# A change to a kernel

A Trainium2 kernel in raw Bass. Each change is traced through the code before it is run; then its result is given, and at the end why.

## The inputs

From the reference program:

~~~python
D_MODEL = 2048
BATCH = 1
SEQ = 256
DEPTH = 1
HEAD_DIM = 64
N_HEADS_SWA = 16
N_KV_SWA = 2
N_HEADS_FOX = 16
WINDOW = 128
BLOCK = 128
D_FF = 5632
CONV_WIDTH = 3
EPS = 1e-6
D_SWA = N_HEADS_SWA * HEAD_DIM
D_KV_SWA = N_KV_SWA * HEAD_DIM
D_FOX = N_HEADS_FOX * HEAD_DIM
D_MIX = D_SWA + D_FOX
D_IN = D_SWA + 2 * D_KV_SWA + 3 * D_FOX + N_HEADS_FOX
CTX_LEN = 256
GRID_W = 64
N_Q_HEADS = D_MODEL // (2 * HEAD_DIM)
N_KV_HEADS = N_Q_HEADS // 4
ATTN_WIDTH = N_Q_HEADS * HEAD_DIM
KV_WIDTH = N_KV_HEADS * HEAD_DIM
POOL_WINDOWS = (2, 4, 8, 16)
POOL_GROUPS = len(POOL_WINDOWS)
POOL_WIDTH = D_MODEL - ATTN_WIDTH
POOL_GROUP_DIM = POOL_WIDTH // POOL_GROUPS
MIX_WIDTH = ATTN_WIDTH + POOL_WIDTH
IN_WIDTH = ATTN_WIDTH + 2 * KV_WIDTH + POOL_WIDTH
D_FF_2 = 4 * D_MODEL
ROPE_BASE = 10000.0
N_MOD = 6
NEG_INF = -1e30
_drawn_inputs = setup_inputs
def setup_inputs(seed=0):
    out = dict(first_inputs(seed))
    for name, value in second_inputs(seed + 1).items():
        if name != "x":
            out[name + "_2"] = value
    return out
def setup_inputs(seed=0):
    import zlib
    import numpy as np
    out = dict(_drawn_inputs(seed))
    spreads = {}
    factors = {'conv_b': 3.515,
     'ctx_2': 6.005,
     'norm_attn_w_2': 8.0,
     'norm_mlp_w_2': 8.0,
     'b_ada_2': 2.928,
     'attn_sink_2': 8.0,
     'pool_scale_2': 4.858,
     'final_norm_w_2': 2.91}
    for name, (base, spread) in spreads.items():
        noise = np.random.default_rng([zlib.crc32(name.encode()), seed]).standard_normal(out[name].shape)
        drawn = base * np.exp(spread * noise) if base else spread * noise
        out[name] = __import__('jax').numpy.asarray(drawn.astype(out[name].dtype))
    for name, factor in factors.items():
        out[name] = (out[name] * factor).astype(out[name].dtype)
    return out
~~~

## The kernel

This version passes the check below. Parts that the changes do not touch are left out, as marked.

~~~python
from contextlib import ExitStack
import numpy as np
import concourse.bass as bass
from concourse import mybir
F32 = mybir.dt.float32
F32R = mybir.dt.float32r
ALU = mybir.AluOpType
ACT = mybir.ActivationFunctionType
AX_X = mybir.AxisListType.X
P = 128
TOK = 256
NB = TOK // P
D = 2048
KT = D // P
DH = 64
SCALE = DH ** -0.5
EPS = 1e-6
N = 512
# ... lines 19 to 21 left out
HEADS = 16
W_IN1 = 4368
QA, KA, VA, QB, KB, VB, FB = 0, 1024, 1152, 1280, 2304, 3328, 4352
FF1 = 5632
GV = N // 2
# ... lines 27 to 30 left out
Q2, K2, V2, U2 = 0, 1024, 1280, 1536
KV2 = 4
FF2 = 8192
GROUPS2 = 4
# ... lines 35 to 42 stand in the diff
C_ID, C_TRI, C_ONE, C_ALI, C_CAU, C_MASK, C_COS, C_SIN, C_END = 0, 128, 256, 384, 768, 1152, 2176, 2304, 2432
PHASES = [("in1", 9, 4), ("out1", 4, 4), ("up1a", 8, 4), ("down1a", 4, 4), ("up1b", 8, 4), ("down1b", 4, 4),
          ("up1c", 6, 4), ("down1c", 4, 3), ("in2", 5, 4), ("out2", 4, 4), ("mlp2", 32, 4)]
FIRST_LOAD, FIRST_EVAC = {}, {}
# ... lines 47 to 82 left out
def build(nc, a):
# ... lines 84 to 90 left out
    KB_ = 1024
# ... lines 92 to 98 left out
    region("ada", 24 * KB_)
    region("tmp", 18 * KB_)
    region("small", nc.sbuf_usable_end - top[0])
    small_at = [at["small"]]
    def place(name, shape, where, off=0, dt=F32):
        return nc.alloc_sbuf_tensor_at(name, shape, dt, offset=at[where] + off)
    def small(name, shape):
        t = nc.alloc_sbuf_tensor_at(name, shape, F32, offset=small_at[0])
        size = 4
        for n in shape[1:]:
            size *= n
        small_at[0] += (size + 31) // 32 * 32
        assert small_at[0] <= nc.sbuf_usable_end
        return t
# ... lines 113 to 115 left out
    h_hi = place("h_hi", [P, KT, TOK], "h", dt=F32R)
    h_lo = place("h_lo", [P, KT, TOK], "h", 16 * KB_, F32R)
    a_hi = place("a_hi", [P, KT, TOK], "act", dt=F32R)
    a_lo = place("a_lo", [P, KT, TOK], "act", 16 * KB_, F32R)
    y = place("y", [P, NB, D], "y")
    x = place("x", [P, NB, D], "x")
# ... lines 122 to 127 stand in the diff
    prod = place("prod", [P, 2, TOK], "tmp", 8 * KB_)
    row = place("row", [P, D], "tmp", 10 * KB_)
    p1 = place("p1", [P, NB, W_IN1], "act")
    sm1 = place("sm1", [P, 4, 3 * P], "y", 4 * KB_)
    pt1 = place("pt1", [P, 4, 3 * P], "y", 10 * KB_)
    slope_id = place("slope_id", [P, HEADS, P], "tmp")
    junk1 = place("junk1", [P, N], "tmp", 15 * KB_)
    assert 2 * W_IN1 * 4 <= (32 + 4) * KB_
    qk1 = place("qk1", [P, 26, TOK], "h")
    tab1 = place("tab1", [P, C_MASK - C_TRI], "h", 26 * KB_)
    cT = place("cT", [P, 3 * P], "h", 30 * KB_)
    TRI, ALI, CAU = 0, C_ALI - C_TRI, C_CAU - C_TRI
    slopes = 2.0 ** (-8.0 * np.arange(1, HEADS + 1) / HEADS)
    p2 = place("p2", [P, NB, W_IN2], "ada")
    c2 = place("c2", [P, NB, N], "ada", 20 * KB_)
    q2t = place("q2t", [P, 8, TOK], "y", 8 * KB_)
    k2t = place("k2t", [P, KV2, 2 * TOK], "act", 8 * KB_)
    sm2 = place("sm2", [P, 4, N], "act", 16 * KB_)
# ... lines 146 to 148 left out
    pool_w = place("pool_w", [P, 4, 2, PG], "h", 16 * KB_)
# ... lines 150 to 156 left out
    junk = place("junk", [P, N], "tmp", 8 * KB_)
    stage = place("stage", [P, 6, P], "y", 4 * KB_)
    ident = small("ident", [P, P])
    gains = small("gains", [P, 120])
    convw = small("convw", [P, 4, CTS])
    bada = small("bada", [P, 96])
    adac = small("adac", [P, 8, KT])
    silu = small("silu", [P, 2, KT])
    comb = small("comb", [P, KT])
    ones_col = small("ones_col", [P, 1])
    ones_again = small("ones_again", [P, 1])
    ssq = small("ssq", [P, 8])
    rstd = small("rstd", [P, 4])
    rstdx = small("rstdx", [P, NB])
    sq = small("sq", [P, NB, 4])
    mx = small("mx", [P, 4, 8])
    nm = small("nm", [P, 4, 8])
    rs = small("rs", [P, 4, 8])
    es = small("es", [P, 4, 8])
    sink1 = small("sink1", [P, HEADS])
    sink2 = small("sink2", [P, HEADS])
    nsink = small("nsink", [P, 2, HEADS])
    bforget = small("bforget", [P, HEADS])
# ... lines 180 to 186 stand in the diff
        return ctx.enter_context(nc.semaphore(name))
    x_in = [sem(f"x_in{g}") for g in range(4)]
    table_in, vec_in, vec2_in, misc_in = sem("table_in"), sem("vec_in"), sem("vec2_in"), sem("misc_in")
    raw_full = [sem(f"raw_full{i}") for i in range(4)]
    hi_ready, lo_ready, step_done = sem("hi_ready"), sem("lo_ready"), sem("step_done")
    bank_evac = sem("bank_evac")
    turned, up_read = sem("turned"), sem("up_read")
    base_ready, tap1, gelu_done, conv_used, a_first, a_ready = (
        sem("base_ready"), sem("tap1"), sem("gelu_done"), sem("conv_used"), sem("a_first"), sem("a_ready"))
    vec_turned, vec2_turned, cols_ready, cols2_ready, silu_e = (
        sem("vec_turned"), sem("vec2_turned"), sem("cols_ready"), sem("cols2_ready"), sem("silu_e"))
    ada_full = [sem("ada_full0"), sem("ada_full1")]
    ada_used, ada_summed, ada_col, ada_zero = sem("ada_used"), sem("ada_summed"), sem("ada_col"), sem("ada_zero")
    squared, mean_ready, root_ready, rstd_ready = sem("squared"), sem("mean_ready"), sem("root_ready"), sem("rstd_ready")
    xn_act, xn_dve, prep_turned, tmp_act, tmp_dve, prep_hi, h_ready = (
        sem("xn_act"), sem("xn_dve"), sem("prep_turned"), sem("tmp_act"), sem("tmp_dve"), sem("prep_hi"), sem("h_ready"))
    x_new = sem("x_new")
    vchain = sem("vchain")
    row_full, x_again, ctx_in, tab1_in, tab2_in, pool_in, final_in = (
        sem("row_full"), sem("x_again"), sem("ctx_in"), sem("tab1_in"), sem("tab2_in"), sem("pool_in"), sem("final_in"))
    y_zero, s_max = sem("y_zero"), sem("s_max")
    z_ready, e_ready, e1_ready, l_ready, lf_ready, c_done, c_ready = (
        sem("z_ready"), sem("e_ready"), sem("e1_ready"), sem("l_ready"), sem("lf_ready"), sem("c_done"), sem("c_ready"))
    slope_ready = sem("slope_ready")
    qk_turned, qk_act, qk_dve = sem("qk_turned"), sem("qk_act"), sem("qk_dve")
    s_ready, es_in, nm_ready, es_ready, p_ready, pt_turned, pt_ready, pt_used, o_evac = (
        sem("s_ready"), sem("es_in"), sem("nm_ready"), sem("es_ready"), sem("p_ready"), sem("pt_turned"),
        sem("pt_ready"), sem("pt_used"), sem("o_evac"))
    dup_ready, rope_done, pooled_mm, pooled_ev, mixed_mm, mixed_hi, mixed_lo = (
# ... lines 216 to 222 stand in the diff
    w_up1 = a["w_up"][0].rearrange("(t p) (two f) -> p t two f", p=P, two=2)
    w_in2, w_out2 = tiles(a["w_in_2"][0]), tiles(a["w_out_2"][0])
    w_up2, w_down2 = tiles(a["w_mlp_up_2"][0]), tiles(a["w_mlp_down_2"][0])
    w_ada = tiles(a["w_ada_2"][0])
# ... lines 227 to 229 left out
    PREP = {"in1": (0, 4), "out1": (4, 4), "up1": (8, 4), "in2": (12, 4), "ctx": (16, 4), "out2": (20, 2), "up2": (22, 4)}
# ... lines 231 to 238 left out
            if 1 <= t <= n:
                gain(t - 1)
            if t >= 2:
                fin(t - 2)
# ... lines 243 to 249 stand in the diff
    @block.sync
    def _(sp):
        for g in range(4):
            if g == 1:
                sp.wait_ge(vec_in, 16 * 9)
            sp.dma_start(x[:, :, g * N:g * N + N], tokens(a["x"])[:, :, g * N:g * N + N]).then_inc(x_in[g], 16)
        def load(l, src, d=0):
            if l >= 4:
                sp.wait_ge(lo_ready, 2 * l - 6 + 2 * d)
            for k in range(2):
                if len(src.shape) == 4:
                    dst, part = raw[:, l % 4, :, GV * k:GV * k + GV], src[:, :, k, :]
                else:
                    rows = slice(STEPK * k, STEPK * k + STEPK)
                    dst, part = raw[:, l % 4, rows, 0:src.shape[2]], src[:, rows, :]
                sp.dma_start(dst, part).then_inc(raw_full[l % 4], 16)
# ... lines 266 to 299 left out
        with sp.Fori(0, GROUPS2) as g:
            for c in range(4):
                chunk(l0 + 4 * c, w_up2, g * (4 * N) + c * N, g * 32)
            for c in range(4):
                for k in range(4):
                    load(l0 + 16 + 4 * c + k,
                         w_down2[:, bass.ds(g * KT + LOADK * k, LOADK), c * N:c * N + N], g * 32)
# ... lines 307 to 311 left out
    def _(pool):
# ... lines 313 to 315 left out
        pool.dma_start(stage[0:96, 5, :], a["b_ada_2"][0].rearrange("(t p) -> t p", p=P)).then_inc(vec2_in, 16)
        pool.wait_ge(x_in[3], 16)
        def ada(run):
            q, first, count = ADA_RUNS[run]
            part, n = ADA_ORDER[q][0], ADA_BASE[run]
# ... lines 321 to 327 stand in the diff
                tile(0, 0, None)
                tile(0, 1, None)
                with pool.Fori(1, count // 2) as t:
                    tile(t, 0, t * 2 - 1)
                    tile(t, 1, t * 2)
            else:
                with pool.Fori(0, count // 2) as t:
                    tile(t, 0, t * 2 + (n - 1))
                    tile(t, 1, t * 2 + n)
        def load_row(src):
            pool.dma_start(row[:], src.broadcast_to([P, D])).then_inc(row_full, 16)
        ada(0)
        pool.wait_ge(bank_evac, FIRST_EVAC["out1"])
        pool.dma_start(tab1[:], a["table"][:, C_TRI:C_MASK]).then_inc(tab1_in, 16)
        ada(1)
        pool.wait_ge(o_evac, 8)
        pool.wait_ge(squared, SQUARED["out1"])
        load_row(a["post_mix_g"])
        ada(2)
        pool.wait_ge(prep_turned, PREP["out1"][0] + 4)
        pool.dma_start(x[:], tokens(a["x"])).then_inc(x_again, 16)
# ... lines 349 to 361 stand in the diff
        pool.dma_start(tab2[:], a["table"][:, C_MASK:C_END]).then_inc(tab2_in, 16)
        pool.wait_ge(bank_evac, FIRST_EVAC["out2"])
        pool.dma_start(pool_a[:], a["pool_table"].rearrange("p b (g t) -> p b g t", g=4)).then_inc(pool_in, 16)
        pool.dma_start(pool_w[:], a["pool_w_2"][0].rearrange("g (c p) d -> p g c d", p=P)).then_inc(pool_in, 16)
        pool.wait_ge(g_stored, 16)
        pool.wait_ge(o_evac, 12)
        pool.wait_ge(mixed_lo, 8)
# ... lines 369 to 377 stand in the diff
        rows = [a["c_2"][0], a["c_ctx_2"], a["pre_mix_g"][0], a["grp_swa_g"][0], a["grp_fox_g"][0], a["pre_ffn_g"][0],
                a["norm_attn_w_2"][0], a["norm_mlp_w_2"][0], a["pool_scale_2"][0]]
        r0 = 0
        for v in rows:
# ... lines 382 to 385 left out
        act.dma_start(sink1[:], a["sinks"].broadcast_to([P, HEADS])).then_inc(misc_in, 16)
        act.dma_start(sink2[:], a["attn_sink_2"].broadcast_to([P, HEADS])).then_inc(misc_in, 16)
        act.dma_start(bforget[:], a["b_forget"].broadcast_to([P, HEADS])).then_inc(misc_in, 16)
# ... lines 389 to 404 left out
        def prep(name, gain, hi, shift=None, pre=None):
            n0, n = PREP[name]
            def scale(g):
# ... lines 408 to 410 left out
                for j in range(2):
                    k = 4 * g + j
                    out = (u_buf, conv)[g % 2][:].rearrange("p a b -> p (a b)")[:, TOK * j:TOK * j + TOK]
                    if gain is None:
                        ins = act.activation(out, tt(g % 2)[:, j, :], ACT.Copy)
                    elif shift is None:
                        ins = act.activation(out, tt(g % 2)[:, j, :], ACT.Copy, scale=gain[:, k:k + 1])
                    else:
                        ins = act.activation(out, tt(g % 2)[:, j, :], ACT.Identity, scale=gain[:, k:k + 1],
                                             bias=shift[:, k:k + 1])
                ins.then_inc(tmp_act, 1)
            def part(g):
# ... lines 423 to 438 left out
        def body(s, d=0, post=None, n=8):
            his(s + 3, 3, d)
            if post:
                post[0]()
            his(s + 6, 1, d)
            if post:
                post[1]()
            his(s + 7, n - 4, d)
# ... lines 447 to 462 left out
        s0 = 2 * FIRST_LOAD["in1"]
# ... lines 464 to 468 left out
        for h in range(HEADS):
            act.activation(slope_id[:, h, :], ident[:], ACT.Copy, scale=float(slopes[h] / SCALE)).then_inc(slope_ready, 1)
# ... lines 471 to 473 left out
        for b in range(NB):
            ins = act.activation(dup1[:, b], twice(p1[:, b, KA:KA + 2 * DH], 2), ACT.Copy)
        ins.then_inc(dup_ready, 1)
# ... lines 477 to 500 left out
        for n in range(2 * HEADS):
# ... lines 502 to 506 left out
            act.activation(pt1[:, n % 4, :], T[:, n % 2, 0:3 * P], ACT.Copy).then_inc(pt_ready, 1)
# ... lines 508 to 515 left out
        s0 = 2 * FIRST_LOAD["out1"]
# ... lines 517 to 531 left out
        def post1(u, tile, du=0, dt=0):
            def taps():
                act.wait_ge(turned, u + 1 + du)
                if u >= 1:
                    act.wait_ge(conv_used, u + du)
                for j in range(CK):
                    t = (tile + j) if j < 2 else (CT1 + tile + j - 2)
                    ins = act.activation(conv[:, j, :], tt(0)[:, j, :], ACT.Identity,
                                         scale=convw[:, 2, bass.ds(t + dt, 1)], bias=convw[:, 3, bass.ds(t + dt, 1)])
                ins.then_inc(base_ready, 1)
            def gelu():
                act.wait_ge(up_read, u + 1 + du)
                act.activation(conv[:, 0:2, :], conv[:, 0:2, :], ACT.Gelu_apprx_tanh).then_inc(gelu_done, 1)
            return taps, gelu
        tile = 0
        for g, n in zip("abc", UPS1):
            s0, u0 = 2 * FIRST_LOAD["up1" + g], UP0["up1" + g]
# ... lines 549 to 571 left out
        s0 = 2 * FIRST_LOAD["in2"]
# ... lines 573 to 579 left out
        for k, col in enumerate((0, N, K2, U2, U2 + N)):
            body(s0 + 8 * k, post=(turned_k, lambda: None) if k == 4 else None)
            evac(lambda b: p2[:, b, col:col + N], (0, 1, 0, 0, 1)[k], s=s0 + 8 * k + 8)
            if k == 2:
                evac(lambda b: c2[:, b, :], 1, s=s0 + 8 * k + 8)
                act.wait_ge(bank_evac, FIRST_EVAC["in2"] + 8)
                for b in range(NB):
                    ins = act.activation(dup2[:, NB + b], twice(c2[:, b, 0:KV2 * DH], KV2), ACT.Copy)
                ins.then_inc(dup_ready, 1)
# ... lines 589 to 609 left out
        for m in range(2 * HEADS):
# ... lines 611 to 614 left out
            act.activation(pt2[:, m % 4, :], T[:, m % 2, :], ACT.Copy).then_inc(pt_ready, 1)
# ... lines 616 to 620 left out
        s0 = 2 * FIRST_LOAD["out2"]
# ... lines 622 to 628 left out
        s0, u0 = 2 * FIRST_LOAD["mlp2"], UP0["mlp2"]
        def post2(u, du):
            def square():
                act.wait_ge(turned, u + 1 + du)
                act.wait_ge(a_ready, u + du)
                act.activation(conv[:], tt(0), ACT.Square).then_inc(up_read, 1)
            return square, lambda: None
        def group2(s, u, d, du, last=False):
            for c in range(4):
                body(s + 8 * c, d, post2(u + c - 1, du) if c else None)
                up_evac(c, s + 8 * c + 8, d, ACT.Relu)
            for c in range(4):
                body(s + 32 + 8 * c, d, None if c else post2(u + 3, du))
                if last and c:
                    new_squares("final")(c - 1)
            if last:
                new_squares("final")(3)
                root("final")
        with act.Fori(0, GROUPS2 - 1) as g:
            group2(s0, u0, g * 64, g * 4)
        group2(s0 + 64 * (GROUPS2 - 1), u0 + 4 * (GROUPS2 - 1), 0, 0, True)
    @block.vector
    def _(dve):
        chain = [0]
        def link(ins):
            chain[0] += 1
            ins.then_inc(vchain, 1)
            dve.wait_ge(vchain, chain[0])
# ... lines 657 to 665 left out
        def ada_op(run, k, d=0, dt=0):
            q, first, _ = ADA_RUNS[run]
            half, n = k % 2, ADA_BASE[run] + k
            dve.wait_ge(ada_full[half], 16 * (n // 2 + 1) + dt * 16)
# ... lines 670 to 676 stand in the diff
        def ada_zeros():
            dve.memset(ada_acc[:], 0.0).then_inc(ada_zero, 1)
        def ada_finish(q):
            dve.wait_ge(ada_summed, q + 1)
            part, bufs = ADA_ORDER[q]
            dve.tensor_tensor(adac[:, part, :], T[:, 3, 0:KT], bada[:, KT * part:KT * part + KT], ALU.add)
            if len(bufs) == 2:
                dve.tensor_tensor(adac[:, 6 + part, :], T[:, 3, KT:2 * KT], bada[:, KT * part:KT * part + KT], ALU.add)
            dve.memset(ones_again[:], 1.0).then_inc(ada_col, 1)
            if q in (1, 2, 3):
                ada_clear(q)
            dve.wait_ge(ada_col, q + 1)
        def ada_clear(q):
            dve.memset(ada_acc[:, 0:min(len(ADA_ORDER[q][1]), 2)], 0.0).then_inc(ada_zero, 1)
            dve.wait_ge(ada_zero, q + 2)
        def root(name, dst, width=D, w=NB):
            k = STAT[name]
            dve.wait_ge(squared, SQUARED[name])
            link(dve.tensor_reduce(ssq[:, 0:w], sq[:].rearrange("p b (h c) -> p (b h) c", c=NB * 4 // w), AX_X, ALU.add))
            dve.tensor_scalar(ssq[:, 0:w], ssq[:, 0:w], 1.0 / width, EPS, ALU.mult, ALU.add).then_inc(mean_ready, 1)
# ... lines 697 to 704 left out
        def prep(name, gain, hi, lo_out, shift=None, pre=None):
            n0, n = PREP[name]
            def scale(g):
# ... lines 708 to 710 left out
                for j in range(2, 4):
                    k = 4 * g + j
                    out = (u_buf, conv)[g % 2][:].rearrange("p a b -> p (a b)")[:, TOK * j:TOK * j + TOK]
                    if gain is None:
                        ins = dve.tensor_copy(out, tt(g % 2)[:, j, :])
                    elif shift is None:
                        ins = dve.tensor_scalar(out, tt(g % 2)[:, j, :], gain[:, k:k + 1], None, ALU.mult)
                    else:
                        ins = dve.tensor_scalar(out, tt(g % 2)[:, j, :], gain[:, k:k + 1], shift[:, k:k + 1],
                                                ALU.mult, ALU.add)
                ins.then_inc(tmp_dve, 1)
# ... lines 722 to 731 left out
        dve.tensor_copy(gains[:], T[:, 3, 0:120]).then_inc(cols_ready, 1)
# ... lines 733 to 742 left out
        s0 = 2 * FIRST_LOAD["in1"]
        with dve.Fori(0, 8) as i:
            for k in range(8):
                lo(s0 + 3 + k, i * 8)
                if k % 2 == 1:
                    half = (k // 2) % 2
                    dve.wait_ge(ada_full[half], 16 + i * 32 + 16 * (k // 4))
                    for c in range(2):
                        ins = dve.scalar_tensor_tensor(out=ada_acc[:, c, half, :], in0=ada_w[:, half, :],
                                                       scalar=silu[:, c, bass.ds(i * 2 + k // 4, 1)],
                                                       in1=ada_acc[:, c, half, :], op0=ALU.mult, op1=ALU.add)
                    ins.then_inc(ada_used, 1)
                    dve.wait_ge(ada_used, i * 4 + k // 2 + 1)
# ... lines 756 to 758 left out
        dve.tensor_copy(bada[:], T[:, 2, 0:96]).then_inc(cols2_ready, 1)
# ... lines 760 to 765 left out
        for b in range(NB):
            ins = dve.tensor_tensor(ct8[:, b, :], p1[:, b, FB:FB + HEADS], bforget[:], ALU.add)
# ... lines 768 to 772 left out
        dve.tensor_scalar(lf[:], lf[:], 1.0, None, ALU.add).then_inc(e1_ready, 1)
# ... lines 774 to 794 left out
        def sinks(n, slot, sink):
            dve.wait_ge(nm_ready, n + 1)
            dve.tensor_tensor(es[:, slot, :].rearrange("p (h b) -> p h b", b=NB), nm[:, slot, :].rearrange("p (h b) -> p h b", b=NB),
                              sink.unsqueeze(2).broadcast_to([P, 4, NB]), ALU.add).then_inc(es_in, 1)
# ... lines 799 to 829 left out
        s0 = 2 * FIRST_LOAD["out1"]
        dve.wait_ge(row_full, 16)
# ... lines 832 to 842 left out
        def residual(name):
            def add(g):
                for b in range(NB):
                    ins = dve.scalar_tensor_tensor(out=x[:, b, g * N:g * N + N], in0=y[:, b, g * N:g * N + N],
                                                   scalar=rstd[:, b:b + 1], in1=x[:, b, g * N:g * N + N],
                                                   op0=ALU.mult, op1=ALU.add)
                ins.then_inc(x_new, 1)
# ... lines 850 to 852 left out
        def body(s, d=0, post=None, n=8, adas=()):
            adas = list(adas)
            for k in range(n):
                lo(s + 3 + k, d)
                if post and k == 2:
                    post[0]()
                elif post and k == 3:
                    post[1]()
                elif not post or k >= 4:
                    left = n - k if not post else n - max(k, 4)
                    for _ in range(-(-len(adas) // left)):
                        ada_op(*adas.pop(0))
        def post1(u, tile, a_tile, du=0, dt=0):
            def taps():
                dve.wait_ge(base_ready, u + 1 + du)
                for tap in (1, 0):
                    k = 2 - tap
                    for j in range(CK):
                        t = (tile + j) if j < 2 else (CT1 + tile + j - 2)
                        ins = dve.scalar_tensor_tensor(out=conv[:, j, k:TOK], in0=tt(0)[:, j, 0:TOK - k],
                                                       scalar=convw[:, tap, bass.ds(t + dt, 1)], in1=conv[:, j, k:TOK],
                                                       op0=ALU.mult, op1=ALU.add)
                    if tap:
                        ins.then_inc(tap1, 1)
                        dve.wait_ge(tap1, u + 1 + du)
                ins.then_inc(up_read, 1)
            def product():
                hi, lo_ = (t[:, bass.ds(a_tile + dt, 2), :] for t in (a_hi, a_lo))
                dve.wait_ge(gelu_done, u + 1 + du)
                dve.tensor_tensor(prod[:], conv[:, 0:2, :], conv[:, 2:4, :], ALU.mult).then_inc(conv_used, 1)
                dve.wait_ge(conv_used, u + 1 + du)
                dve.tensor_copy(hi, prod[:]).then_inc(a_first, 1)
                dve.wait_ge(a_first, u + 1 + du)
                dve.tensor_tensor(lo_, prod[:], hi.bitcast(F32), ALU.subtract).then_inc(a_ready, 1)
            return taps, product
        def down_evac(c, e, d=0):
            dve.wait_ge(step_done, e + d)
            for b in range(NB):
                dve.tensor_tensor(y[:, b, c * N:c * N + N], y[:, b, c * N:c * N + N], G[:, 2 * (c % 2) + b, :],
                                  ALU.add).then_inc(bank_evac, 1)
        def times_row(c):
            dve.wait_ge(squared, SQUARED["up1"] + 2 * c + 2)
            cols = slice(c * N, c * N + N)
            link(dve.tensor_tensor(y[:, :, cols], y[:, :, cols], row[:, cols].unsqueeze(1).broadcast_to([P, NB, N]),
# ... lines 897 to 905 stand in the diff
                body(s0 + 2, n=6, adas=[(run_up, k) for k in range(first)])
            else:
                body(s0, adas=[(run_up, k) for k in range(first)])
            if fin_up is not None:
                ada_finish(fin_up)
            if g == "a":
                dve.wait_ge(y_zero, 2)
            if n == 8:
                with dve.Fori(0, n - 1) as i:
                    body(s0 + 8, i * 8, post1(u0, tile, 0, i, i * 2),
# ... lines 916 to 930 stand in the diff
                        dve.wait_ge(row_full, 32)
                    times_row(c - 1)
        times_row(3)
        root("y2", rstd)
        for g in range(4):
            residual("in2")(g)
        root("in2", rstdx)
        def combine(norm, part):
# ... lines 939 to 945 stand in the diff
        sin = tab2[:, SIN2:SIN2 + 2 * DH].rearrange("p (b r s d) -> p b r s d", b=NB, r=2, s=2)
        def rotate(b, first, heads, done):
            cols = slice(DH * first, DH * (first + heads))
            qk = p2[:, b, cols].rearrange("p (h d) -> p h d", d=DH)
            qk5 = p2[:, b, cols].rearrange("p (h r s d) -> p h r s d", r=2, s=2, d=16)
            rot5 = rot[:, 0:heads, :].rearrange("p h (r s d) -> p h r s d", r=2, s=2)
            for s in range(2):
                ins = dve.tensor_tensor(rot5[:, :, :, s, :], qk5[:, :, :, 1 - s, :],
                                        sin[:, b, :, s, :].unsqueeze(1).broadcast_to([P, heads, 2, 16]), ALU.mult)
            link(ins)
            link(dve.tensor_tensor(qk, qk, cos[:, b, :].unsqueeze(1).broadcast_to([P, heads, DH]), ALU.mult))
            dve.tensor_tensor(qk, qk, rot[:, 0:heads, :], ALU.add).then_inc(rope_done, 1)
# ... lines 958 to 962 left out
        s0 = 2 * FIRST_LOAD["in2"]
# ... lines 964 to 966 left out
        prep("ctx", comb, a_hi, a_lo, adac[:, 6, :], scale_rows(y, y, lambda g: rstd[:, 1:2]))
# ... lines 968 to 974 left out
        for b in range(NB):
            ins = dve.tensor_copy(dup2[:, b], twice(p2[:, b, K2:K2 + KV2 * DH], KV2))
        ins.then_inc(dup_ready, 1)
# ... lines 978 to 1003 left out
        s0 = 2 * FIRST_LOAD["out2"]
        dve.wait_ge(row_full, 48)
        for c in range(4):
# ... lines 1007 to 1009 left out
            for b in range(NB):
                dve.tensor_tensor(y[:, b, cols], G[:, 2 * (c % 2) + b, :], row[:, cols], ALU.mult).then_inc(bank_evac, 1)
            dve.wait_ge(bank_evac, FIRST_EVAC["out2"] + 2 * c + 2)
            dve.tensor_tensor(x[:, :, cols], x[:, :, cols], y[:, :, cols], ALU.add).then_inc(x_new, 1)
# ... lines 1014 to 1016 left out
        prep("up2", comb, h_hi, h_lo, adac[:, 3, :], scale_rows(x, y))
        def post2(u, c, du):
            def split():
                dve.wait_ge(up_read, u + 1 + du)
                dve.tensor_copy(a_hi[:, 4 * c:4 * c + 4, :], conv[:]).then_inc(a_first, 1)
                dve.wait_ge(a_first, u + 1 + du)
# ... lines 1023 to 1033 stand in the diff
                    dve.wait_ge(bank_evac, FIRST_EVAC["mlp2"] + 16 * GROUPS2 - 8 + 2 * c + 2)
# ... lines 1035 to 1046 stand in the diff
            cols = slice(g * N, g * N + N)
            for b in range(NB):
                ins = dve.scalar_tensor_tensor(out=y[:, b, cols], in0=x[:, b, cols], scalar=rstdx[:, b:b + 1],
                                               in1=final_row[:, cols], op0=ALU.mult, op1=ALU.mult)
            ins.then_inc(out_ready, 1)
    @block.tensor
    def _(pe):
        def step(s, parity, acts, kt, first, last, ready=None, d=0, width=N):
            pe.wait_ge(hi_ready, s + 1 + d)
            pe.wait_ge(lo_ready, s + 1 + d)
            if ready is not None:
                pe.wait_ge(*ready)
            for j in range(STEPK):
                wh, wl = w_hi[:, s % 4, j, 0:width], w_lo[:, s % 4, j, 0:width]
                for n, (hi, lo) in enumerate(acts):
                    for b in range(NB):
                        out = G[:, 2 * (parity if n == 0 else 1) + b, 0:width]
                        ah, al = hi[:, kt + j, b * P:b * P + P], lo[:, kt + j, b * P:b * P + P]
                        f, l = first and j == 0, last and j == STEPK - 1
                        pe.matmul(out, ah, wh, start=f, stop=False)
                        pe.matmul(out, ah, wl, start=False, stop=False)
                        mm = pe.matmul(out, al, wh, start=False, stop=l)
            mm.then_inc(step_done, 1)
        def steps(s, k0, k1, parity, acts, ready, e=None, d=0, de=0, per=8, width=N):
            if k0 == 0 and e is not None and not (isinstance(e, int) and e <= 0):
                pe.wait_ge(bank_evac, e + de)
            for k in range(k0, k1):
                step(s + k, parity, acts, STEPK * k, k == 0, k == per - 1, ready(k), d, width)
# ... lines 1075 to 1077 left out
        H, A = [(h_hi, h_lo)], [(a_hi, a_lo)]
        def turn_prep(name, src, waits=()):
            n0, n = PREP[name]
            for g in range(n):
# ... lines 1082 to 1091 left out
                for j in range(4):
                    for b in range(NB):
                        mm = pe.transpose(tt(g % 2)[:, j, b * P:b * P + P], src[:, b, (4 * g + j) * P:(4 * g + j + 1) * P],
                                          ident[:])
                mm.then_inc(prep_turned, 1)
        def ada_sum(q):
            pe.wait_ge(ada_used, ADA_END[q])
            if q >= 1:
                pe.wait_ge(ada_col, q)
            for c, acc in enumerate(accs(q)):
                for t in range(KT):
                    mm = pe.matmul(T[:, 3, KT * c + t:KT * c + t + 1], acc[:, t // 8, (t % 8) * P:(t % 8 + 1) * P], ones_col[:],
                                   start=True, stop=True)
            mm.then_inc(ada_summed, 1)
        pe.wait_ge(table_in, 16)
        pe.wait_ge(vec_in, 16 * 9)
        pe.transpose(T[:, 3, 0:120], stage[0:120, 0, :], ident[0:120, 0:120]).then_inc(vec_turned, 1)
        pe.wait_ge(cols_ready, 1)
        turn_prep("in1", x)
        s0, r = 2 * FIRST_LOAD["in1"], prepped("in1")
# ... lines 1112 to 1120 left out
        pe.transpose(T[:, 2, 0:96], stage[0:96, 5, :], ident[0:96, 0:96]).then_inc(vec2_turned, 1)
        ada_sum(0)
        pe.wait_ge(ada_col, 1)
        QK = ([QA + P * t for t in range(8)] + [-1, -2] + [QB + P * t for t in range(8)]
              + [KB + P * t for t in range(8)])
        for g in range(7):
# ... lines 1127 to 1135 left out
            for j, col in enumerate(QK[4 * g:4 * g + 4]):
                for b in range(NB):
                    src = p1[:, b, col:col + P] if col >= 0 else dup1[:, b, -1 - col].rearrange("p a d -> p (a d)")
                    mm = pe.transpose(tt(g % 2)[:, j, b * P:b * P + P], src, ident[:])
            mm.then_inc(qk_turned, 1)
# ... lines 1141 to 1144 left out
        def scores1(n):
# ... lines 1146 to 1156 left out
            for blk, (c0, w) in enumerate(((0, P), (P, 2 * P))):
                mm = pe.matmul(bank[:, c0:c0 + w], qk1[rows, q, P * blk:P * blk + P], qk1[rows, k, 0:w],
                               start=False, stop=blk == NB - 1)
            mm.then_inc(s_ready, 1)
        def turn_p(n, src, width):
# ... lines 1162 to 1164 left out
            for j in range(width // P):
                mm = pe.transpose(T[:, n % 2, P * j:P * j + P], src[:, P * j:P * j + P], ident[:])
            mm.then_inc(pt_turned, 1)
# ... lines 1168 to 1192 left out
        s0, e0, r = 2 * FIRST_LOAD["out1"], FIRST_EVAC["out1"], prepped("out1")
        with pe.Fori(0, 2) as i:
            for c in range(2):
                steps(s0 + 8 * c, 0, 8, c, H, r, e0 + 2 * (c - 1), i * 16, i * 4)
        turn_prep("up1", x)
        def turn_up(u, e, d=0, du=0, de=0):
            pe.wait_ge(bank_evac, e + de)
            if u >= 1:
                pe.wait_ge(up_read, u + du)
            for j in range(CK):
# ... lines 1203 to 1209 stand in the diff
            def ready(k, u0=u0):
                return a_ready, u0 + k + 1
            def up_pair(s, e, u, d, de, du, tail=False, finish=None):
                for c in range(2):
                    steps(s + 8 * c, 2, 8, c, H, r, d=d)
                    if tail and c == 1:
                        steps(sd, 0, 2, 0, A, ready, ed - 2, per=per)
                    else:
                        steps(s + 8 * c + 8, 0, 2, 1 - c, H, r, e + 2 * c, d, de)
                    turn_up(u + c, e + 2 * c + 2, d, du, de)
                    if c == 0 and finish is not None:
                        ada_sum(finish)
            steps(s0, 0, 2, 0, H, r, e0 - 2 if g != "a" else e0)
# ... lines 1223 to 1226 left out
            up_pair(s0, e0, u0, 0, 0, 0, finish=fin_up)
            with pe.Fori(0, n // 2 - 2) as i:
                up_pair(s0 + 16, e0 + 4, u0 + 2, i * 16, i * 4, i * 2)
            up_pair(s0 + 8 * n - 16, e0 + 2 * n - 4, u0 + n - 2, 0, 0, 0, tail=True)
            for c in range(4):
# ... lines 1232 to 1241 stand in the diff
        for k in range(2):
            steps(s0 + 8 * k, 0, 8, k, H, r, e0 + 2 * (k - 1))
        turn_prep("ctx", y)
        pe.wait_ge(bank_evac, e0 + 4)
        for k in range(8):
            step(s0 + 16 + k, 0, H + A, STEPK * k, k == 0, k == 7, (h_ready, PREP["ctx"][0] + k // 2 + 1))
        def turn_qk(g):
            pe.wait_ge(qk_act, 7 + g - 1)
            pe.wait_ge(qk_dve, 6 + g - 1)
            for j in range(4):
                for b in range(NB):
# ... lines 1253 to 1258 left out
                    mm = pe.transpose(out, src, ident[:])
            mm.then_inc(qk_turned, 1)
        steps(s0 + 24, 0, 8, 0, H, r, e0 + 6)
# ... lines 1262 to 1269 left out
        pe.wait_ge(bank_evac, e0 + 10)
# ... lines 1271 to 1282 left out
        def pv2(m):
# ... lines 1284 to 1289 left out
            for j in range(4):
                v = p2[:, j, V2 + kv:V2 + kv + DH] if j < 2 else c2[:, j - 2, 256 + kv:256 + kv + DH]
                mm = pe.matmul(T[:, 2 + b % 2, at_:at_ + DH], pt2[:, m % 4, P * j:P * j + P], v, start=j == 0, stop=j == 3)
            mm.then_inc(pt_used, 1)
# ... lines 1294 to 1296 left out
        for g in range(4):
            for c in range(2):
                for b in range(NB):
                    mm = pe.matmul(G[:, g, TOK * c:TOK * c + TOK], p2[:, b, U2 + PG * g + P * c:U2 + PG * g + P * c + P],
                                   pool_a[:, b, g, :], start=b == 0, stop=b == NB - 1)
            mm.then_inc(pooled_mm, 1)
        pe.wait_ge(pooled_ev, 4)
        for j in range(8):
# ... lines 1305 to 1307 left out
            for c in range(2):
                mm = pe.matmul(G[:, j % 4, 0:TOK], pool_w[:, g, c, P * dt:P * dt + P], pooled[:, 2 * g + c, :],
                               start=c == 0, stop=c == 1)
            mm.then_inc(mixed_mm, 1)
# ... lines 1312 to 1314 left out
        s0, e0, n0 = 2 * FIRST_LOAD["out2"], FIRST_EVAC["out2"], PREP["out2"][0]
        def r(k):
            return h_ready, n0 + min(k // 2, 1) + 1
        with pe.Fori(0, 2) as i:
# ... lines 1319 to 1339 stand in the diff
         "w_ada_2", "b_ada_2", "w_in_2", "attn_sink_2", "pool_w_2", "pool_scale_2", "w_out_2", "w_mlp_up_2",
         "w_mlp_down_2", "final_norm_w_2"]
def kernel(**inputs):
    import concourse.bacc as bacc
# ... lines 1344 to 1347 left out
    for name, value in [(n, inputs[n]) for n in NAMES] + [("table", table), ("pool_table", pool_table)]:
        value = np.ascontiguousarray(value)
        arrays["in_" + name] = value
        aps[name] = nc.dram_tensor("in_" + name, value.shape, mybir.dt.from_np(value.dtype), kind="ExternalInput").ap()
    aps["out"] = nc.dram_tensor("out", (1, TOK, D), F32, kind="ExternalOutput").ap()
# ... lines 1353 to 1355 left out
~~~

## The check

Each version is built for the chip and then run in the instruction-level simulator with its race detector on. The run must end, and the outputs must be finite and agree with the reference within bounds. A version can fail by a data race, a semaphore race, a deadlock, NaN or inf, wrong values, a read of memory that it has not written, or a refusal by the build. The simulator fills memory that was never written with NaN and refuses most reads of bytes that still belong to an earlier tile. The race detector takes semaphore waits and drains, with what follows from them, as order. Queue order serves between TensorE's matmuls and transposes, except in the row-tile case below; on another engine it does not order a compute instruction's write after an earlier compute instruction's read, whatever the distance. It also counts as data races, when nothing orders them, two engines on one PSUM bank and 32-partition quadrant, reads included; two matmuls from different row tiles of one tiling mode into one bank and quadrant; and two Pool instructions in which different Q7 cores both read or both write the same 16 partitions, the cores being counted from each operand's start partition. A wait on an engine's compute instruction covers its earlier compute instructions. Most reads of SBUF or PSUM bytes last written under another tensor's name are refused, padding included.

## Change 1, to the kernel above

~~~diff
--- before.py
+++ after.py
@@ -35,8 +35,9 @@
 WINDOWS = (2, 4, 8, 16)
 PG = 256
 ADA_HALF = 1024
-ADA_ORDER = ((0, (0, 1)), (5, (0,)), (2, (0,)), (3, (0,)), (1, (1, 2)), (4, (0,)))
+ADA_ORDER = ((0, (0, 1)), (2, (0,)), (3, (0,)), (4, (0,)), (1, (1, 2)), (5, (0,)))
 ADA_RUNS = ((0, 0, 32), (1, 0, 16), (1, 16, 16), (2, 0, 32), (4, 0, 16), (3, 0, 32), (4, 16, 16), (5, 0, 32))
+ADA_LAST = len(ADA_RUNS) - 1
 ADA_BASE = [sum(r[2] for r in ADA_RUNS[:n]) for n in range(len(ADA_RUNS))]
 ADA_END = [max(b + r[2] for b, r in zip(ADA_BASE, ADA_RUNS) if r[0] == q) for q in range(len(ADA_ORDER))]
 NEG = -1e30
@@ -122,6 +123,8 @@
     o1 = place("o1", [P, NB, D], "x")
     ada_w = place("ada_w", [P, 2, ADA_HALF], "ada")
     ada_acc = place("ada_acc", [P, 2, 2, ADA_HALF], "ada", 8 * KB_)
+    ada_w5 = place("ada_w5", [P, 2, ADA_HALF], "ada", 8 * KB_)
+    ada_acc5 = place("ada_acc5", [P, 2, ADA_HALF], "ada", 16 * KB_)
     ada_third = place("ada_third", [P, 2, ADA_HALF], "tmp", 10 * KB_)
     u_buf = place("u_buf", [P, NB, N], "tmp")
     conv = place("conv", [P, CK, TOK], "tmp", 4 * KB_)
@@ -180,7 +183,7 @@
     z = small("z", [P, NB, HEADS])
     lf = small("lf", [P, NB, HEADS])
     ct8 = small("ct8", [P, NB, HEADS])
-    grow = small("grow", [16, 2, P])
+    grow = small("grow", [16, P])
     G = ctx.enter_context(nc.psum_tensor("G", [P, 4, N], F32))
     T = ctx.enter_context(nc.psum_tensor("T", [P, 4, N], F32))
     def sem(name):
@@ -216,7 +219,8 @@
         sem("dup_ready"), sem("rope_done"), sem("pooled_mm"), sem("pooled_ev"), sem("mixed_mm"), sem("mixed_hi"), sem("mixed_lo"))
     g_turned, g_copied, g_stored = sem("g_turned"), sem("g_copied"), sem("g_stored")
     out_ready, out_stored = sem("out_ready"), sem("out_stored")
-    ada_rows = nc.dram_tensor("ada_rows", (2, D), F32, kind="Internal").ap()
+    row_summed, row_added = sem("row_summed"), sem("row_added")
+    ada_rows = nc.dram_tensor("ada_rows", (1, D), F32, kind="Internal").ap()
     def tiles(w):
         return w.rearrange("(t p) n -> p t n", p=P)
     w_in1, w_out1, w_down1 = tiles(a["w_in"][0]), tiles(a["w_out"][0]), tiles(a["w_down"][0])
@@ -243,7 +247,11 @@
     def twice(src, n):
         return src.rearrange("p (g d) -> p g d", d=DH).unsqueeze(2).broadcast_to([P, n, 2, DH])
     def accs(q):
+        if q == ADA_RUNS[ADA_LAST][0]:
+            return [ada_acc5[:]]
         return [ada_third[:] if i == 2 else ada_acc[:, i] for i in ADA_ORDER[q][1]]
+    def ada_tiles(run):
+        return ada_w5 if run == ADA_LAST else ada_w
     def tt(pair):
         return T[:, 2 * pair:2 * pair + 2, :].rearrange("p a (j n) -> p (a j) n", n=TOK)
     block = ctx.enter_context(nc.Block())
@@ -321,7 +329,7 @@
             def tile(t, half, wait):
                 if wait is not None:
                     pool.wait_ge(ada_used, wait)
-                pool.dma_start(ada_w[:, half, :],
+                pool.dma_start(ada_tiles(run)[:, half, :],
                                w_ada[:, bass.ds(t + first // 2, 1), part * D + half * ADA_HALF:part * D + (half + 1) * ADA_HALF]
                                .rearrange("p a n -> p (a n)")).then_inc(ada_full[half], 16)
             if run == 0:
@@ -349,13 +357,12 @@
         pool.wait_ge(x_new, X_NEW["up1"] + 4)
         pool.memset(y[:], 0.0).then_inc(y_zero, 1)
         pool.memset(ada_third[:], 0.0).then_inc(y_zero, 1)
-        for run in range(3, 7):
+        for run in range(3, ADA_LAST):
             ada(run)
-        ada(7)
         pool.wait_ge(ada_col, 5)
         load_row(a["post_ffn_g"])
         pool.wait_ge(g_copied, 1)
-        pool.dma_start(ada_rows.rearrange("r (t p) -> t r p", p=P), grow[:]).then_inc(g_stored, 16)
+        pool.dma_start(ada_rows.rearrange("r (t p) -> t (r p)", p=P), grow[:]).then_inc(g_stored, 16)
         pool.wait_ge(h_ready, PREP["in2"][0] + 4)
         pool.dma_start(y[:], tokens(a["ctx_2"])).then_inc(ctx_in, 16)
         pool.wait_ge(h_ready, PREP["ctx"][0] + 4)
@@ -369,9 +376,11 @@
         load_row(ada_rows[0:1, :])
         pool.dma_start(final_row[:], a["final_norm_w_2"].rearrange("(a n) -> a n", a=1).broadcast_to([P, D])).then_inc(final_in, 16)
         pool.wait_ge(bank_evac, FIRST_EVAC["mlp2"])
-        load_row(ada_rows[1:2, :])
+        load_row(a["b_ada_2"][:, 5 * D:6 * D])
+        pool.memset(ada_acc5[:], 0.0).then_inc(y_zero, 1)
         pool.wait_ge(prep_turned, PREP["up2"][0] + 4)
         pool.memset(y[:], 0.0).then_inc(y_zero, 1)
+        ada(ADA_LAST)
     @block.scalar
     def _(act):
         act.dma_start(ident[:], a["table"][:, C_ID:C_ID + P]).then_inc(table_in, 16)
@@ -670,7 +679,7 @@
             if n:
                 dve.wait_ge(ada_used, n + d)
             for c, acc in enumerate(accs(q)):
-                ins = dve.scalar_tensor_tensor(out=acc[:, half, :], in0=ada_w[:, half, :],
+                ins = dve.scalar_tensor_tensor(out=acc[:, half, :], in0=ada_tiles(run)[:, half, :],
                                                scalar=silu[:, c, bass.ds(dt + (first + k) // 2, 1)],
                                                in1=acc[:, half, :], op0=ALU.mult, op1=ALU.add)
             ins.then_inc(ada_used, 1)
@@ -897,9 +906,9 @@
                                    ALU.mult))
         tile = 0
         for g, n, run_up, run_down, fin_up, fin_down in (("a", 8, 3, 4, None, 2), ("b", 8, 5, 6, None, 3),
-                                                         ("c", 6, 7, None, 4, 5)):
+                                                         ("c", 6, None, None, 4, None)):
             s0, u0 = 2 * FIRST_LOAD["up1" + g], UP0["up1" + g]
-            first, each = (4, 4) if n == 8 else (7, 5)
+            first, each = (4, 4) if n == 8 else (0, 0)
             if g == "a":
                 los(s0 + 3, 2)
                 ada_finish(1)
@@ -916,15 +925,14 @@
                          adas=[(run_up, first + k, i * each, i * (each // 2)) for k in range(each)])
             else:
                 for c in range(1, n):
-                    body(s0 + 8 * c, 0, post1(u0 + c - 1, tile + 2 * c - 2, 2 * c - 2),
-                         adas=[(run_up, first + each * (c - 1) + k) for k in range(each)])
+                    body(s0 + 8 * c, 0, post1(u0 + c - 1, tile + 2 * c - 2, 2 * c - 2))
             tile += 2 * n
             s0, per = 2 * FIRST_LOAD["down1" + g], 8 if n == 8 else 6
             for c in range(4):
                 body(s0 + per * c, 0, post1(u0 + n - 1, tile - 2, 2 * n - 2) if c == 0 else None, per,
                      adas=[(run_down, 4 * c + k) for k in range(4)] if run_down is not None else ())
                 down_evac(c, s0 + per * c + per)
-                if c == 0:
+                if c == 0 and fin_down is not None:
                     ada_finish(fin_down)
                 if n == 6 and c:
                     if c == 1:
@@ -939,7 +947,7 @@
             link(dve.tensor_scalar(comb[:], adac[:, part, :], 1.0, None, ALU.add))
             link(dve.tensor_tensor(comb[:], comb[:], gains[:, norm:norm + KT], ALU.mult))
         dve.wait_ge(g_turned, 1)
-        dve.tensor_copy(grow[:].rearrange("t r p -> t (r p)"), T[0:16, 3, 0:2 * P]).then_inc(g_copied, 1)
+        dve.tensor_copy(grow[:], T[0:16, 3, 0:P]).then_inc(g_copied, 1)
         combine(NORM_A, 1)
         prep("in2", comb, h_hi, h_lo, adac[:, 0, :], scale_rows(x, y))
         cos = tab2[:, COS2:COS2 + 2 * DH].rearrange("p (b d) -> p b d", b=NB)
@@ -1023,11 +1031,14 @@
                 dve.tensor_tensor(a_lo[:, 4 * c:4 * c + 4, :], conv[:], a_hi[:, 4 * c:4 * c + 4, :].bitcast(F32),
                                   ALU.subtract).then_inc(a_ready, 1)
             return lambda: None, split
-        def group2(s, u, d, du, last=False):
+        def group2(s, u, d, du, first=0, dk=0, dt=0, last=False):
             for c in range(4):
-                body(s + 8 * c, d, post2(u + c - 1, c - 1, du) if c else None)
+                body(s + 8 * c, d, post2(u + c - 1, c - 1, du) if c else None,
+                     adas=[(ADA_LAST, first + 2 * c + k, dk, dt) for k in range(2)])
             for c in range(4):
                 body(s + 32 + 8 * c, d, None if c else post2(u + 3, 3, du))
+                if last and c == 0:
+                    g_row()
                 down_evac(c, s + 32 + 8 * c + 8, d)
                 if last:
                     cols = slice(c * N, c * N + N)
@@ -1035,12 +1046,17 @@
                     link(dve.tensor_tensor(y[:, :, cols], y[:, :, cols],
                                            row[:, cols].unsqueeze(1).broadcast_to([P, NB, N]), ALU.mult))
                     dve.tensor_tensor(x[:, :, cols], x[:, :, cols], y[:, :, cols], ALU.add).then_inc(x_new, 1)
+        def g_row():
+            dve.wait_ge(row_full, 64)
+            for c in range(4):
+                dve.wait_ge(row_summed, c + 1)
+                link(dve.tensor_tensor(row[:, c * N:c * N + N], row[:, c * N:c * N + N], T[:, 2 + c % 2, :], ALU.add))
+                dve.memset(ones_again[:], 1.0).then_inc(row_added, 1)
         s0, u0 = 2 * FIRST_LOAD["mlp2"], UP0["mlp2"]
-        dve.wait_ge(y_zero, 3)
+        dve.wait_ge(y_zero, 4)
         with dve.Fori(0, GROUPS2 - 1) as g:
-            group2(s0, u0, g * 64, g * 4)
-        dve.wait_ge(row_full, 64)
-        group2(s0 + 64 * (GROUPS2 - 1), u0 + 4 * (GROUPS2 - 1), 0, 0, True)
+            group2(s0, u0, g * 64, g * 4, 0, g * 8, g * 4)
+        group2(s0 + 64 * (GROUPS2 - 1), u0 + 4 * (GROUPS2 - 1), 0, 0, 8 * (GROUPS2 - 1), last=True)
         root("final", rstdx)
         dve.wait_ge(final_in, 16)
         for g in range(4):
@@ -1203,7 +1219,7 @@
                 for b in range(NB):
                     mm = pe.transpose(tt(0)[:, j, b * P:b * P + P], u_buf[:, b, P * j:P * j + P], ident[:])
             mm.then_inc(turned, 1)
-        for g, n, fin_up, fin_down in (("a", 8, None, 2), ("b", 8, None, 3), ("c", 6, 4, 5)):
+        for g, n, fin_up, fin_down in (("a", 8, None, 2), ("b", 8, None, 3), ("c", 6, 4, None)):
             s0, e0, u0, r = 2 * FIRST_LOAD["up1" + g], FIRST_EVAC["up1" + g], UP0["up1" + g], prepped("up1")
             sd, ed = 2 * FIRST_LOAD["down1" + g], FIRST_EVAC["down1" + g]
             per = 8 if n == 8 else 6
@@ -1232,10 +1248,8 @@
                 steps(sd + per * c, 2 if c == 0 else 0, per, c % 2, A, ready, ed + 2 * (c - 1), per=per)
                 if c == 0 and fin_down is not None:
                     ada_sum(fin_down)
-        pe.wait_ge(ada_col, 6)
-        for n, part in enumerate((2, 5)):
-            mm = pe.transpose(T[0:KT, 3, P * n:P * n + P], adac[:, part, :], ident[:])
-        mm.then_inc(g_turned, 1)
+        pe.wait_ge(ada_col, 5)
+        pe.transpose(T[0:KT, 3, 0:P], adac[:, 2, :], ident[:]).then_inc(g_turned, 1)
         pe.wait_ge(g_copied, 1)
         turn_prep("in2", y)
         s0, e0, r = 2 * FIRST_LOAD["in2"], FIRST_EVAC["in2"], prepped("in2")
@@ -1319,21 +1333,32 @@
             for c in range(2):
                 steps(s0 + 8 * c, 0, 8, c, H, r, e0 + 2 * (c - 1), i * 16, i * 4)
         turn_prep("up2", y)
+        def row_sum():
+            pe.wait_ge(ada_used, ADA_END[ADA_RUNS[ADA_LAST][0]])
+            for c in range(4):
+                if c >= 2:
+                    pe.wait_ge(row_added, c - 1)
+                pe.matmul(T[:, 2 + c % 2, :], ones_col[:].broadcast_to([P, P]), ada_acc5[:, c // 2, c % 2 * N:c % 2 * N + N],
+                          start=True, stop=True).then_inc(row_summed, 1)
         s0, e0, u0, r = 2 * FIRST_LOAD["mlp2"], FIRST_EVAC["mlp2"], UP0["mlp2"], prepped("up2")
-        with pe.Fori(0, GROUPS2) as g:
-            d, de, du = g * 64, g * 16, g * 4
+        def group2(s, e, u, d=0, de=0, du=0, last=False):
             def ready(k):
-                return a_ready, u0 + k // 2 + 1 + du
-            steps(s0, 0, 2, 0, H, r, e0 - 2, d, de)
+                return a_ready, u + k // 2 + 1 + du
+            steps(s, 0, 2, 0, H, r, e - 2, d, de)
             for c in range(4):
-                steps(s0 + 8 * c, 2, 8, c % 2, H, r, d=d)
+                steps(s + 8 * c, 2, 8, c % 2, H, r, d=d)
                 if c < 3:
-                    steps(s0 + 8 * c + 8, 0, 2, (c + 1) % 2, H, r, e0 + 2 * c, d, de)
+                    steps(s + 8 * c + 8, 0, 2, (c + 1) % 2, H, r, e + 2 * c, d, de)
                 else:
-                    steps(s0 + 32, 0, 2, 0, A, ready, e0 + 6, d, de)
-                turn_up(u0 + c, e0 + 2 * c + 2, d, du, de)
+                    steps(s + 32, 0, 2, 0, A, ready, e + 6, d, de)
+                turn_up(u + c, e + 2 * c + 2, d, du, de)
             for c in range(4):
-                steps(s0 + 32 + 8 * c, 2 if c == 0 else 0, 8, c % 2, A, ready, e0 + 8 + 2 * (c - 1), d, de)
+                if c == 0 and last:
+                    row_sum()
+                steps(s + 32 + 8 * c, 2 if c == 0 else 0, 8, c % 2, A, ready, e + 8 + 2 * (c - 1), d, de)
+        with pe.Fori(0, GROUPS2 - 1) as g:
+            group2(s0, e0, u0, g * 64, g * 16, g * 4)
+        group2(s0 + 64 * (GROUPS2 - 1), e0 + 16 * (GROUPS2 - 1), u0 + 4 * (GROUPS2 - 1), last=True)
     ctx.close()
 NAMES = ["x", "pre_mix_g", "w_in", "b_forget", "sinks", "grp_swa_g", "grp_fox_g", "w_out", "post_mix_g", "pre_ffn_g",
          "w_up", "conv_w", "conv_b", "w_down", "post_ffn_g", "c_2", "ctx_2", "c_ctx_2", "norm_attn_w_2", "norm_mlp_w_2",
~~~

### Trace

1. The hunks, in order.
 - ADA_ORDER: q1..q5 become parts 2, 3, 4, 1, 5. ADA_LAST = 7.
 - `ada_w5` is placed at ada+8K, `ada_acc5` at ada+16K, 8 KiB each.
 - `grow` shrinks to [16, P].
 - Semaphores `row_summed` and `row_added` are added; `ada_rows` becomes (1, D).
 - `accs` and the new `ada_tiles` choose the new buffers for run 7.
 - Pool's `tile` uses `ada_tiles(run)`. Pool loops over runs 3..6 and the `grow` store has a new view.
 - Pool's tail loads `b_ada_2` part 5 into `row`, zeroes `ada_acc5` (y_zero), zeroes y, then issues run 7.
 - DVE `ada_op` reads `ada_tiles(run)`.
 - DVE up1/down1: group "c" has no ada work and no fin_down.
 - DVE copies T[0:16, 3, 0:P] to `grow`.
 - DVE `group2` gains ada ops and `g_row`; the y_zero wait becomes 4.
 - PE drops fin_down 5, waits on ada_col 5 and makes one transpose.
 - PE gains `row_sum` (T banks 2 and 3); `group2` becomes a function with the last group peeled.

2. Counts of the reordered modulation. ADA_BASE is 0, 32, 48, 64, 96, 112, 144, 160. ADA_END is q0 32, q1 64, q2 96, q3 144, q4 160, q5 192. Does each sum come after its ops? Group "a" runs 3 (q2) and 4, then finishes 2 with 96 reached. Group "b" runs 5 and 6, then finishes 3 with 144 reached. Group "c" finishes 4 with 160. q1, q2 and q3 all use `ada_acc[:, 0]`, cleared by `if q in (1, 2, 3)`; the clear after q3 is unused but harmless. ada_col ends at 5, and both `pe.wait_ge(ada_col, 5)` and Pool's wait match it. Closed.

3. Group "c" with `first, each = (0, 0)`: `range(first)` is empty, so `run_up` None is never used as an index. In `body`, `-(-0 // left)` is 0. `if c == 0 and fin_down is not None` guards the finish. Closed.

4. The transpose. `adac[:, 2, :]` is [128, 16], the output T[0:16, 3, 0:128], and the copy fills `grow` [16, 128]. Part 2 was finished at q1. Merging `(r p)` with r = 1 names the same 128 consecutive elements. The value chain is consistent.

5. The new buffers in "ada". `p2` covers 0..20K if W_IN2 is 2560, and `c2` 20K..24K. The writers `pool.memset(ada_acc5[:], 0.0)` and run 7's DMA come after `pool.wait_ge(bank_evac, FIRST_EVAC["mlp2"])`. That count includes out2's evacuations on DVE, which follow PE's out2 matmuls, which follow PE's reads of `p2` and `c2`. `row`'s last reader in out2 is the multiply that increments bank_evac, so reloading `row` is ordered too. The definition of `final_row` is left out, so its overlap cannot be settled. y_zero is 2 + 1 + 1 = 4, matching `dve.wait_ge(y_zero, 4)`.

6. Run 7 by hand. Pool's tile(0, 0) waits ada_used 159 and tile(0, 1) waits 160, both already met by 160 finished ops. DVE k=0 waits ada_full[0] ≥ 16*(80+1) = 1296; DMA number 81 on that half gives it. Group 1 adds dt*16 = 64, with k from 8 and silu column 4. The last group has first = 24, k = 24..31, columns 12..15. A body with `post` places its two ops at k = 4 and 5. All 32 ops are issued, so ada_used reaches 192. Closed.

7. `row_sum` operands. `ones_col[:].broadcast_to([P, P])` is an fp32 stationary operand of step 0, and `ada_acc5` slices are [128, 512] fp32; each output fills one bank, which the Trainium skill's PSUM page allows. Column c*512 is half c//2, offset c%2*512, so the sum matches `row[:, c*N:...]`. Banks 2 and 3 were last read in prep "up2", which `r` orders through h_ready. Values and banks are in order.

8. Can `row_sum` finish? Its waits are `pe.wait_ge(ada_used, 192)` and, for c = 2 and 3, `pe.wait_ge(row_added, c - 1)`. Let s be the last group's first step. PE's program there is: steps s+26..s+31, then s+32 and s+33 (`steps(s + 32, 0, 2, ...)`), `turn_up(u + 3)`, `row_sum()`, then s+34 onward. The 192nd ada op stands in DVE's body(s+24) after `lo(s + 32)`, which needs nothing from PE beyond s+28 by slot reuse. So ada_used is met, and matmuls c = 0 and c = 1 run.

9. For c = 2 PE needs row_added ≥ 1. The only increment is in `g_row`: `dve.memset(ones_again[:], 1.0).then_inc(row_added, 1)`. Where does DVE reach it? The lines are `body(s + 32 + 8 * c, d, None if c else post2(u + 3, 3, du))` and then `if last and c == 0: g_row()`. So DVE must first finish body(s+32), which calls `lo(s + 35)` through `lo(s + 42)`.

10. Can body(s+32) finish while PE stands in `row_sum`? PE reads `w_lo[:, s % 4, j, 0:width]`, so steps s+34 and s+38 share a slot. `lo(s + 38)`, at k = 3, refills the slot that step s+34 has yet to read. PE issues s+34 only after `row_sum`. The body of `lo` is left out (lines 657 to 665), but with four slots it must hold until step s+34 is done, else the passing kernel would overwrite live weights. Thus `lo` can run to s+37 with steps up to s+33 done, and stops at s+38.

11. Could another engine break the ring? ACT's body also feeds slots modulo 4 and does not increment row_added. SP's loads wait on `lo_ready`, and Pool has nothing more to give after run 7. `dve.wait_ge(row_full, 64)` inside `g_row` is met, but it stands behind the blocked body. PE executes its stream in order, so s+34 cannot pass the wait on row_added. The ring is: PE c = 2 waits on row_added; DVE waits on step_done for s+34; s+34 stands behind `row_sum` in PE's stream.

12. Is the ring dependent on timing? No. Both positions are fixed by program order. Two banks let only c = 0 and c = 1 go ahead of `g_row`, and there are four chunks. Even if all ada ops finish early, the third matmul still needs DVE past body(s+32).

13. Weighing. The reordering, space, counts and operands close, apart from the unseen place of `final_row`. The fault is in the peeled last group: `row_sum` before step s+34 requires `g_row`, which stands after `lo(s + 42)`. It occurs on every schedule, and no earlier failure was found in the printed lines. The forecast is that the run stops in the last mlp2 group with PE and DVE waiting on each other.

Verdict before the run: it deadlocks (chance of passing: 4 in 100).

### Result

The version deadlocked.

~~~text
DeadlockException: Deadlock detected!
simulate(): machine quiescent with 22 timeline(s) still parked — deadlock:
  core 0 I-16099: parked on SemWait { wait: SyncWait { sync_type: semaphore, id: 190, ant_name: Some("row_added"), wait_mode: sem_ge_imm, wait_value: Some(1), wait_reg: None }, receive_overhead_ns: 29 }
  core 0 I-16569: parked on SemWait { wait: SyncWait { sync_type: semaphore, id: 96, ant_name: Some("barrier_Pool_Activation_PE_DVE_SP_gather"), wait_mode: sem_ge_imm, wait_value: Some(4), wait_reg: None }, receive_overhead_ns: 8 }
  core 0 I-16690: parked on SemWait { wait: SyncWait { sync_type: semaphore, id: 113, ant_name: Some("lo_ready"), wait_mode: sem_ge_reg, wait_value: None, wait_reg: Some("SP_tmp_1070") }, receive_overhead_ns: 0 }
  core 0 I-4270: parked on SemWait { wait: SyncWait { sync_type: semaphore, id: 114, ant_name: Some("step_done"), wait_mode: sem_ge_imm, wait_value: Some(667), wait_reg: None }, receive_overhead_ns: 8 }
  core 0 I-7022: parked on SemWait { wait: SyncWait { sync_type: semaphore, id: 112, ant_name: Some("hi_ready"), wait_mode: sem_ge_imm, wait_value: Some(671), wait_reg: None }, receive_overhead_ns: 7 }
[cut]
~~~

## Trying a fix

Steps 9 to 11 found this. The last group has s = 632, so `step_done` 667 is step s+34 and `hi_ready` 671 is slot refill s+38; `row_added` 1 is PE in `row_sum`. Moving `g_row` ahead of `body(s + 32)` breaks this; its other waits are already reachable.

~~~diff
--- before.py
+++ after.py
@@ -1037,7 +1037,7 @@
                      adas=[(ADA_LAST, first + 2 * c + k, dk, dt) for k in range(2)])
             for c in range(4):
-                body(s + 32 + 8 * c, d, None if c else post2(u + 3, 3, du))
                 if last and c == 0:
                     g_row()
+                body(s + 32 + 8 * c, d, None if c else post2(u + 3, 3, du))
                 down_evac(c, s + 32 + 8 * c + 8, d)
                 if last:
~~~

Before `g_row` the Vector engine has issued `lo` through s+34 and all 32 ada operations, so PE can run steps s+32 and s+33, `turn_up(u + 3)` and `row_sum`, trading banks 2 and 3 with `g_row`. `lo(s + 35)` is then held until the row is ready, but PE needs nothing from it before s+35. Counts and link order stay the same. The remaining risk is a hidden race or an overlap with the unprinted `final_row`; neither looks likely. Chance of passing: 88 in 100.

The patched version passed the check.

The run confirms the cycle and its cure in the simulator; the patched version was not run on a chip. The patch cures the fault: `g_row` now stands before the body whose refills needed PE beyond `row_sum`, and nothing of the change is undone. It also orders more, since `lo(s + 35)` onward and `post2(u + 3, 3, du)` wait for all four chunks. Moving `row_sum` to `c == 1` on PE is likely another cure.

## Why change 1 failed

Each engine's program order, as the code writes it, decides the case: an increment must not stand behind work that needs the waiting engine's later steps. Before the change PE's mlp2 lines held no wait of their own for the modulation row. A Pool DMA loaded it, and DVE waited on `row_full` ahead of the last group. A chip would hang too: the Trainium skill's page on debugging hangs lists unsatisfiable semaphore waits as a cause.

The trace in hindsight. The forecast was right, and by the real cause; steps 8 to 10 decided it. Step 11 has one false link: "DVE waits on step_done for s+34". The parked waits are on `step_done` and `hi_ready`, so DVE likely waits on `hi_ready` for s+38 while ACT waits on `step_done`; the ring runs through ACT. Step 2 has the order slightly wrong: the finish of q2 stands after the first four of run 4's 16 ops, and that of q3 after the first four of run 6's, though 96 and 144 are reached as it says. Step 10 inferred the hold of `lo` from left-out lines; the message bears out a hold at s+38. Step 5 left the place of `final_row` open; the patched version keeps those buffers and passes the check, which settles that doubt for the simulator.

To carry over. When a wait is put into one engine's stream, as for a reduction with more chunks than banks, check that the engine that gives the increment can reach it without work that the first engine issues only after the wait. Trace that through shared buffers, such as the weight slots here, and every engine that refills them.
